# A change to a kernel

A Trainium2 kernel in Tile. Each change is traced through the code before it is run; then its result is given, and at the end why.

## The inputs

From the reference program:

~~~python
D_MODEL = 1024
BATCH = 1
SEQ = 1024
DEPTH = 1
DEC_BATCH = 1
DEC_SEQ = 1024
PAST_LEN = 128
N_META = 16
GRID_W = 64
HEAD_DIM = 64
N_Q_HEADS = 8
N_KV_HEADS = 2
ATTN_WIDTH = N_Q_HEADS * HEAD_DIM
KV_WIDTH = N_KV_HEADS * HEAD_DIM
LRU_WIDTH = D_MODEL - ATTN_WIDTH
LRU_BLOCKS = 8
LRU_BLOCK_W = LRU_WIDTH // LRU_BLOCKS
IN_WIDTH = ATTN_WIDTH + 2 * KV_WIDTH + 2 * LRU_WIDTH
CONV_W = 4
CONV_LEFT = 2
LRU_C = 8.0
ROPE_AXIS_DIM = HEAD_DIM // 2
ROPE_THETA = 10000.0
Q_BLOCK = 128
FFN_HIDDEN = -(-8 * D_MODEL // (3 * 256)) * 256
EPS = 1e-6
kernel_name = "hymba_griffin_axial_gqa_encoder"
_drawn_inputs = setup_inputs
def setup_inputs(seed: int = 0) -> dict:
    key = jax.random.key(seed)
    ks = jax.random.split(key, 24)
    f32 = jnp.float32
    nrm = lambda k, shape, scale: scale * jax.random.normal(k, shape, f32)
    gain = lambda k, shape: 1.0 + 0.02 * jax.random.normal(k, shape, f32)
    u = jax.random.uniform(ks[14], (DEPTH, 2, LRU_WIDTH), f32, minval=0.9, maxval=0.999)
    s = u ** (1.0 / LRU_C)
    lru_lam = jnp.log(s) - jnp.log1p(-s)
    return {
        "x_prompt": jax.random.normal(ks[0], (BATCH, SEQ, D_MODEL), f32),
        "x_sample": jax.random.normal(ks[1], (DEC_BATCH, DEC_SEQ, D_MODEL), f32),
        "meta_tokens": nrm(ks[2], (N_META, D_MODEL), 1.0),
        "norm_mix_g": gain(ks[3], (DEPTH, D_MODEL)),
        "w_in": nrm(ks[4], (DEPTH, D_MODEL, IN_WIDTH), D_MODEL ** -0.5),
        "q_norm_g": gain(ks[5], (DEPTH, HEAD_DIM)),
        "k_norm_g": gain(ks[6], (DEPTH, HEAD_DIM)),
        "conv_w": nrm(ks[7], (DEPTH, CONV_W, LRU_WIDTH), CONV_W ** -0.5),
        "conv_b": nrm(ks[8], (DEPTH, LRU_WIDTH), 0.01),
        "lru_w_a": nrm(ks[9], (DEPTH, 2, LRU_BLOCKS, LRU_BLOCK_W, LRU_BLOCK_W), LRU_BLOCK_W ** -0.5),
        "lru_b_a": nrm(ks[10], (DEPTH, 2, LRU_WIDTH), 0.01),
        "lru_w_x": nrm(ks[11], (DEPTH, 2, LRU_BLOCKS, LRU_BLOCK_W, LRU_BLOCK_W), LRU_BLOCK_W ** -0.5),
        "lru_b_x": nrm(ks[12], (DEPTH, 2, LRU_WIDTH), 0.01),
        "lru_lam": lru_lam,
        "attn_out_g": gain(ks[15], (DEPTH, ATTN_WIDTH)),
        "lru_out_g": gain(ks[16], (DEPTH, LRU_WIDTH)),
        "w_out": nrm(ks[17], (DEPTH, D_MODEL, D_MODEL), D_MODEL ** -0.5),
        "norm_ffn_g": gain(ks[18], (DEPTH, D_MODEL)),
        "w_gate_up": nrm(ks[19], (DEPTH, D_MODEL, 2 * FFN_HIDDEN), D_MODEL ** -0.5),
        "w_down": nrm(ks[20], (DEPTH, FFN_HIDDEN, D_MODEL), FFN_HIDDEN ** -0.5),
        "final_norm_g": gain(ks[21], (D_MODEL,)),
    }
def setup_inputs(seed=0):
    import zlib
    import numpy as np
    out = dict(_drawn_inputs(seed))
    spreads = {}
    factors = {'q_norm_g': 4.66,
     'k_norm_g': 4.675,
     'lru_b_a': 21.95,
     'lru_b_x': 8.0,
     'attn_out_g': 14.993,
     'lru_out_g': 15.025,
     'norm_ffn_g': 5.18,
     'final_norm_g': 7.489}
    for name, (base, spread) in spreads.items():
        noise = np.random.default_rng([zlib.crc32(name.encode()), seed]).standard_normal(out[name].shape)
        drawn = base * np.exp(spread * noise) if base else spread * noise
        out[name] = __import__('jax').numpy.asarray(drawn.astype(out[name].dtype))
    for name, factor in factors.items():
        out[name] = (out[name] * factor).astype(out[name].dtype)
    return out
~~~

## The kernel

This version passes the check below. Parts that the changes do not touch are left out, as marked.

~~~python
import itertools
from contextlib import ExitStack
import concourse.bass as bass
import concourse.tile as tile
from concourse import mybir
from concourse._compat import with_exitstack
from concourse.masks import make_identity
F32 = mybir.dt.float32
F32R = mybir.dt.float32r
AF = mybir.ActivationFunctionType
ALU = mybir.AluOpType
AX = mybir.AxisListType
PSUM = bass.MemoryType.PSUM
P = 128
D = 1024
KD = D // P
NT = 1024
TT = NT // P
# ... lines 19 to 41 left out
class Engine:
# ... lines 43 to 61 left out
    def __getattr__(self, op):
        fn = getattr(self.eng, op)
        def emit(*args, **kw):
# ... lines 65 to 70 left out
            ins = [a for a in aps if not any(a is o for o in aps[:1])]
# ... lines 72 to 103 left out
class Plan:
# ... lines 105 to 141 left out
    def ready(self, ins, outs):
        t = 0.0
        for aps, k in ((ins, 0), (outs, 1)):
            for ap in aps:
# ... lines 146 to 149 left out
                if d is None:
# ... lines 151 to 176 left out
    def spawn(self, g, wait=0.0):
        self.tasks.append([self.now + wait, g])
        return g
    def tick(self, us=0.0):
        self.now += us
        for e in list(self.tasks):
            if e[0] <= self.now + 1e-6:
                end, self.end = self.end, 0.0
                self.depth += 1
                try:
                    wait = next(e[1])
                    e[0] = max(self.now + 0.05, self.end - self.LEAD) if wait is None else self.now + wait
# ... lines 189 to 192 left out
    def live(self, *gs):
        return any(e[1] is g for e in self.tasks for g in gs)
# ... lines 195 to 206 left out
def hymba_kernel(ctx, tc, ins, outs, dbg=None):
# ... lines 208 to 212 left out
    spawn, tick, live, wait_for, finish, drain = (
        plan.spawn, plan.tick, plan.live, plan.wait_for, plan.finish, plan.drain)
    sb = ctx.enter_context(tc.tile_pool(name="sb", bufs=1))
    ctx.enter_context(tc.manual_schedule())
    def slot(tag, shape, dt=F32, name=None):
        if tag == "rope":
            return sm.tile(shape, dt, tag=tag, name=name, bufs=1)
        return sb.tile(shape, dt, tag=tag, name=name or tag)
    def fv(ap):
        return ap.bitcast(F32)
    def dump(name, ap):
        if dbg is not None and name in dbg:
# ... lines 225 to 229 left out
    negh = sb.tile([P, TT], F32, name="negh")
    dve.memset(negh, -0.5)
    sm = ctx.enter_context(tc.tile_pool(name="sm", bufs=4))
    ps = ctx.enter_context(tc.tile_pool(name="ps", bufs=1, space=PSUM))
    dr = ctx.enter_context(tc.tile_pool(name="dr", bufs=1, space=bass.MemoryType.DRAM))
    ropeC = {n: sb.tile([P, TT, HD], F32, name="ropeC" + n) for n in "qk"}
    ropeS = {n: sb.tile([P, TT, HD], F32, name="ropeS" + n) for n in "qk"}
# ... lines 237 to 252 left out
    def setup_rope(T_, arena):
# ... lines 254 to 263 left out
        for nm, g, scale in (("k", gk_b, 1.0), ("q", gq_b, 0.125)):
# ... lines 265 to 269 left out
            pool.tensor_tensor(ropeC[nm], rc, gs[:, None, :].to_broadcast([P, TT, HD]), ALU.mult)
            yield
            gv = gs.rearrange("p (a b c) -> p a b c", a=2, b=2)
            for a in range(2):
                for b in range(2):
                    c0 = a * 32 + b * 16
                    pool.tensor_tensor(
                        ropeS[nm][:, :, c0:c0 + 16],
                        rs[:, :, c0:c0 + 16],
                        gv[:, a, 1 - b, :][:, None, :].to_broadcast([P, TT, 16]),
# ... lines 280 to 315 left out
    def rstd(src_ss, n, width, cols=1):
        ms = sm.tile([P, cols], F32, tag=f"ms{cols}", name="ms")
        pool.tensor_scalar(ms[:n], src_ss, 1.0 / width, EPS, ALU.mult, ALU.add)
        r = sm.tile([P, cols], F32, tag=f"rs{cols}", name="rs")
        pool.tensor_tensor(r[:n], ms[:n], negh[:n, :cols], ALU.pow)
        return r
    class WStream:
# ... lines 323 to 339 left out
        def split(self, hi=None, lo=None):
# ... lines 341 to 345 left out
            hi = slot(f"wh{(i + self.odd) % 2}", [P, 4, 256], F32R, name="whi") if hi is None else hi
            lo = slot(f"wl{(i + self.odd) % 2}", [P, 4, 256], F32R, name="wlo") if lo is None else lo
# ... lines 348 to 375 left out
    S_K, S_C, S_CH, S_CL, S_XIN, S_GW, S_GR = (f"s{i}" for i in range(10, 17))
    w_in = ins["w_in"][0]
    w_out = ins["w_out"][0]
    def norm_task(src, dst, g_b, n):
        ss = sm.tile([P, 1], F32, tag="ss", name="ss")
        act.activation(dst[:n], src[:n], AF.Square, accum_out=ss[:n])
        yield
        r = rstd(ss[:n], n, D)
        yield
        dve.scalar_tensor_tensor(dst[:n], src[:n], r[:n], g_b[:n], ALU.mult, ALU.mult)
    def trans_half(mk, xn, xs, c0, n, hf, later=False):
# ... lines 387 to 396 left out
        if later:
            return spawn(evac())
# ... lines 399 to 412 left out
    def p1_begin(T, b):
# ... lines 414 to 429 left out
        T.g = sm.tile([P, D], F32, tag="rope", name="gmix", bufs=1)
# ... lines 431 to 436 left out
    def xload(T, t):
        T.xt[t] = slot(XT_TAGS[t % 4], [P, D], name="xt")
        sync.dma_start(out=T.xt[t], in_=T.x[t * P:(t + 1) * P, :])
    def xnorm(T, t):
        T.xn[t] = slot(XN_TAGS[t % 4], [P, D], name="xn")
        yield from norm_task(T.xt.pop(t), T.xn[t], T.g, P)
        if t + 4 < TT:
            xload(T, t + 4)
    def xload_all(T, ts):
        for t in ts:
            if t in (4, 5):
                if t == 4:
                    T.xv = slot("V", [P, 2, D], name="xv")
                T.xn[t] = T.xv[:, t - 4]
            else:
                T.xn[t] = slot((S_CH, S_CL, "s2", "s3", None, None, S_XIN, S_GW)[t], [P, D], name="xn")
            sync.dma_start(out=T.xn[t], in_=T.x[t * P:(t + 1) * P, :])
    def xnorm_all(T, ts, mk):
        for t in ts:
            ss = sm.tile([P, 2], F32, tag="ssf", name="ssx")
# ... lines 457 to 461 left out
            r = rstd(ss[:, 0:1], P, D)
# ... lines 463 to 466 left out
    def xtrans_all(T, hf, ts, mk, gap):
        for t in ts:
# ... lines 469 to 474 left out
    def p1(T, b):
# ... lines 476 to 486 left out
        def next_t():
            t = last_t.get(T.tset[(T.ti + 1) % len(T.tset)])
            return 0.0 if t is None else plan.last.get(t.name, 0.0) - plan.now
# ... lines 490 to 493 left out
        ktok = slot(S_K, [P, TT, P], name="ktok")
        vst = slot("V", [P, TT, NKV, P], F32R, name="vst")
        qtok = []
        def norm_rope(ps, dst, C, S, nt, H, tmp, done, then=None):
# ... lines 498 to 503 left out
            ss = sm.tile([P, nt * H], F32, tag=f"ssh{nt * H}", name="ssh")
# ... lines 505 to 549 left out
        def q_ropes():
            while (0, 0) not in r_done or b == 0 and live(rp):
                yield
            yield from q_rope(0, 0, rope_tmp(lambda: slot(S_GR, [P, D], name="ropet")))
            while live(*lru_tasks):
                yield
            for qc, t, j in ((1, 0, 0), (0, 2, 6), (1, 2, 13), (0, 4, 20), (1, 4, 27), (0, 6, 35), (1, 6, 43)):
                while (qc, t) not in r_done or T.n_sub < j:
                    yield
                yield from q_rope(qc, t, rope_tmp(lambda: sm.tile([P, D], F32, tag="rope", name="ropet", bufs=1)))
# ... lines 560 to 566 left out
        def kv_meta_post(kp):
# ... lines 568 to 575 left out
            ss = sm.tile([P, NKV], F32, tag="ssh2", name="ssh")
# ... lines 577 to 592 left out
        def q_mm(qc, wbase, order, ready):
            banks = []
            for kh in range(2):
                wh, wl = ws.take(wbase + kh)
                for t in range(TT):
# ... lines 598 to 603 left out
                    if t % 2 == 1 and kh == 1:
# ... lines 605 to 607 left out
                        spawn(q_post(banks[i], t - 1, qc))
# ... lines 609 to 679 left out
        def lru_task(ct):
            while b == 0 and live(lr):
                yield
            live_c[ct] = spawn(conv_task(ct))
# ... lines 684 to 702 left out
            for i, (d, c0, c1) in enumerate([(0, 0, NM), (0, NM, NM + 512), (0, NM + 512, L),
# ... lines 704 to 712 left out
                live_g[ct].append(spawn(gate_task(ct, d, c0, c1)))
# ... lines 714 to 724 left out
            rec = sm.tile([P, NT], F32, tag="rope", name="rec", bufs=1)
# ... lines 726 to 740 left out
            live_f[ct] = spawn(fwd())
            live_r[ct] = spawn(rev())
# ... lines 743 to 760 left out
        class LruMM:
# ... lines 762 to 783 left out
            def evac(self, ai):
# ... lines 785 to 789 left out
                if lin:
# ... lines 791 to 797 left out
                    if c1 == L:
                        lru_tasks.append(spawn(lru_task(ct)))
                else:
# ... lines 801 to 803 left out
                    live_z.setdefault(ct, []).append(spawn(gelu_task(ct, o, c0 - NM)))
# ... lines 805 to 807 left out
            def rest(self, pins=range(NPIN)):
# ... lines 809 to 811 left out
                for ais in (pins, range(NPIN, NPIN + 2)):
                    for kh in range(2):
                        for ai in ais:
                            self.piece(ai, kh)
                        if kh == 0 and ais is not pins:
# ... lines 817 to 835 left out
        def kv_mm(t, tag, w, tmp):
# ... lines 837 to 841 left out
            r_tasks.append(spawn(kv_post(kp, t, 1, lambda n: (tmp[:, 0], tmp[:, 1]))))
        if b == 0:
# ... lines 844 to 846 left out
            xmn = slot(S_GR, [P, D], name="xmn")
            second = (wx[:, 0], wx[:, 1]), (wx[:, 2], wx[:, 3])
            xm = spawn(xm_task(), 5.0)
            early = spawn(split_task(second), 18.0)
            setup = slot(S_Z[3], [P, 1024], name="setup")
            rp, lr = spawn(setup_rope(T, setup)), spawn(setup_lru(setup), 20.0)
# ... lines 853 to 858 left out
            nx.append(spawn(xnorm(T, 1)))
            for t in range(1, TT + 1):
                if t + 1 < TT:
                    nx.append(spawn(xnorm(T, t + 1)))
# ... lines 863 to 869 left out
                for hf in range(2):
                    next(kv, None)
                    if t < TT:
# ... lines 873 to 890 left out
            r_tasks.append(spawn(kv_meta_post(mp)))
        else:
            second = [tuple(slot(tag, [P, 4, 256], F32R, name="wkv") for tag in tags)
                      for tags in (("s6", "s7"), ("s3", "s5"))]
            early = spawn(split_task(second))
            mm0 = LruMM(0, first)
        mm0.rest(() if b == 0 else range(NPIN))
        if b == 1:
            finish(early)
            ktmp = sm.tile([P, 4, 2, P], F32, tag="rope", name="kropet", bufs=1)
            for t in range(TT):
# ... lines 902 to 906 left out
        T.n_kv = TT
# ... lines 908 to 928 left out
        def h_task():
            while live(T.k_task, *lru_tasks):
                yield
            T.h = slot("H", [P, TT, D], name="h")
            for t in range(TT):
# ... lines 934 to 963 left out
        T.ropes = spawn(q_ropes())
# ... lines 965 to 972 left out
        for kh, t in T.q1:
            if t == 0:
                T.k_task = spawn(k_prep())
                spawn(h_task())
            if t == TT - 1:
                break
        T.z_task = spawn(z_task())
# ... lines 980 to 983 left out
    def attention(T, b):
# ... lines 985 to 1016 left out
        def out_l():
# ... lines 1018 to 1026 left out
            spawn(splits((0, 1)))
            while live(T.z_task) or plan.ready([T.zs[:]], []) > plan.now:
                yield
            sp = bank("d1", [P, TT, 2], "sp")
            for t in range(TT):
                pe.matmul(sp[:, t, :], lhsT=T.zs[:, t * P:(t + 1) * P], rhs=ones2, start=True, stop=True)
            ssl = sm.tile([P, TT], F32, tag="ssl", name="ssl")
            dve.tensor_copy(ssl, sp[:, :, 0])
            rl = rstd(ssl, P, LW, TT)
            for ck in range(4):
# ... lines 1037 to 1040 left out
                for t in range(TT):
# ... lines 1042 to 1045 left out
                if ck < 2:
                    spawn(splits((ck + 2,)))
                if ck == 2:
                    T.wa_task = spawn(wa_task())
        pt_b = []
        p_tags = [S_GR, "s4", "s5", "s6"]
# ... lines 1052 to 1068 left out
        def wa_task():
            raws = [wa_raw(0), wa_raw(1)]
            for i in range(4):
                hf, pr = divmod(i, 2)
                while T.n_l < (3 * TT + 4, 4 * TT)[hf]:
# ... lines 1074 to 1107 left out
        def rowmax(j):
            nm_t[j] = sm.tile([P, 1], F32, tag="m3", name="m3")
            dve.tensor_reduce(nm_t[j], S[:, :, :347], AX.XY, ALU.max, negate=True)
        def expo(j):
# ... lines 1112 to 1114 left out
            ssum = sm.tile([P, 1], F32, tag="ssum", name="ssum")
            act.activation(pt.rearrange("p (a b) -> p a b", a=3), S[:, :, :347], AF.Exp, bias=nm, accum_out=ssum)
            p_t[j] = (pt, ssum)
        def normalise(j):
            pt, ssum = p_t[j]
            r = sm.tile([P, 1], F32, tag="rsum", name="rsum")
# ... lines 1121 to 1156 left out
        def pv(hd):
# ... lines 1158 to 1163 left out
            for k in range(TT):
                for s in range(2):
                    pe.matmul(o, lhsT=vst[:, k, v, :], rhs=pt_b[u][:, s, k, :], start=(k == 0 and s == 0),
                              stop=(k == TT - 1 and s == 1))
# ... lines 1168 to 1177 left out
        def a_prep(qb):
            while T.n_l < (3 + qb % 2) * TT or T.a_done < qb - 1 or T.n_at < qb * NH + 4:
# ... lines 1180 to 1202 left out
        def out_a(qb):
            ah, al = a_t[qb]
            rs = []
            def ra(s):
                if not rs:
# ... lines 1208 to 1213 left out
                    ssa = sm.tile([P, 2], F32, tag="ssa", name="ssa")
# ... lines 1215 to 1238 left out
        T.hd = dr.tile([P, TT, D], F32, name=f"hd{b}")
        T.ad = dr.tile([P, 2, 2, NHT // 2, 512], F32, name=f"ad{b}")
        def x2norm(t, g2):
# ... lines 1242 to 1245 left out
            x2[t] = slot(X2S[t], [P, D], name="x2n")
# ... lines 1247 to 1250 left out
        def x2norms():
            g2 = []
            for t in range(TT):
                spawn(x2norm(t, g2))
            while T.a_done < 1 or live(T.ropes):
                yield
            g = sm.tile([P, D], F32, tag="rope", name="gffn", bufs=1)
# ... lines 1258 to 1269 left out
        def x_alloc(n, tags, at=0, both=None):
            tl = both if both is not None else slot(tags[0], [P, 2, 4, 512], F32R, name="x" + n)
# ... lines 1272 to 1283 left out
        def x_side():
# ... lines 1285 to 1322 left out
            for q in range(4):
                b11, b21, b12, b22 = blocks(q)
                t23 = slot(("s6", "s2")[q % 2], [P, 2, 512], name="t23")
# ... lines 1326 to 1343 left out
        ffn_t = spawn(ffn_start())
        spawn(x2norms())
        for qb in range(4):
            spawn(a_prep(qb))
# ... lines 1348 to 1355 left out
        for j in range(-1, NSUB + 2):
# ... lines 1357 to 1364 left out
            if j == 2:
                assert next(T.q1, None) is None
                pt_b.extend(slot(t, [P, 2, TT, 256], F32R, name="pt") for t in T.xb)
# ... lines 1368 to 1398 left out
        for step in filler:
            tick()
            if next(T.side, False) is False and step is False:
                plan.idle()
        T.out_done = True
        while not T.x_go:
            if next(T.side) is False:
# ... lines 1406 to 1409 left out
    def ffn_stream(T, b):
# ... lines 1411 to 1413 left out
        trun_tags = ("s4", "s6", S_XIN, S_C, "s2", S_GW)
# ... lines 1415 to 1432 left out
        L0, L1 = slice(0, 512), slice(512, D)
# ... lines 1434 to 1440 left out
        for c in range(NC):
            items.append((("P5", c), [P, 2, 512], [(lambda r: r.rearrange("p a b -> p (a b)"), rows(2 * c, slice(0, D)))]))
# ... lines 1443 to 1471 left out
        def prep_gu(p, t):
# ... lines 1473 to 1483 left out
            if src is None:
# ... lines 1485 to 1554 left out
        def prep(n):
            while T.n_prep2 < len(T.units):
# ... lines 1557 to 1561 left out
                if T.before_prep(u) is False:
# ... lines 1563 to 1571 left out
    def ffn(T, b, nxt):
# ... lines 1573 to 1580 left out
        def bank(s, i, name):
            tag = PB[s][i]
            return mk_d([P, 512], name) if tag is None else ps.tile([P, 512], F32, tag=tag, name=name)
# ... lines 1584 to 1614 left out
        def gu_unit(p, t):
            xn = dict(GU)[p]
            if p == "P1":
# ... lines 1618 to 1621 left out
                pu = slot(("s6", S_GR)[t % 2], [P, 2, 512], name="p1u2")
# ... lines 1623 to 1653 left out
                if n == 2 and half == 0:
                    v.a = slot("s5", [P, 2, 512], name="act")
                if n == 2:
                    act.activation(v.a[:, half], bk, AF.Tanh, scale=0.5)
                    dve.scalar_tensor_tensor(v.a[:, half], v.a[:, half], 1.0, bk, ALU.add, ALU.mult)
                elif n == 3:
                    dve.scalar_tensor_tensor(v.a[:, half], v.a[:, half], 0.5, bk, ALU.mult, ALU.mult)
            if n == 1:
                T.b12_free = True
            if n == 3:
                sync.dma_start(out=T.ad[:, :, 0, 0, :], in_=v.a)
        xa, xb = T.xa, T.xb
        def a_load(i, j, c0, tile, at, n):
            sync.dma_start(out=tile[:, at:at + n], in_=T.ad[:, i - 1, j - 1, c0:c0 + n, :])
            for c in range(n):
                A[i, j, c0 + c] = tile[:, at + c]
        last = NHT - 1
        hold = {}
        def gu_hook(p, t):
            if t == last - 1 and p == "P7":
                T.trun_tile(0)
            if t < last:
                return
            if p == "P1":
                a_load(1, 1, 0, slot(xb[0], [P, 8, 512], name="aA"), 0, 8)
                T.trun_tile(2)
            elif p == "P6":
                hold["B"] = slot(xb[1], [P, 8, 512], name="aB")
                a_load(1, 1, 8, hold["B"], 0, 2)
            elif p == "P2":
                hold["C"] = slot(xa[0], [P, 8, 512], name="aC")
                T.trun_tile(4)
            elif p == "P7":
                hold["D"] = slot(xa[1], [P, 8, 512], name="aD")
            elif p == "P5":
                v4 = slot("V", [P, 4, 512], name="aV")
                w, s7 = (slot(x, [P, 2, 512], name="aS") for x in (f"wl{b}", "s7"))
                hold["V"] = v4
                a_load(1, 2, 0, w, 0, 2)
                a_load(1, 2, 2, s7, 0, 2)
            elif p == "P3":
                for c in (6, 8, 10):
                    T.trun_tile(c)
                a_load(1, 1, 10, hold["B"], 2, 1)
                k4, s5 = (slot(x, [P, 2, 512], name="aS") for x in (S_K, "s5"))
                a_load(1, 2, 4, k4, 0, 2)
                a_load(1, 2, 6, s5, 0, 1)
                a_load(1, 2, 7, hold["V"], 0, 4)
                h = T.h = slot("H", [P, TT, D], name="h")
                for t_ in range(TT):
                    sync.dma_start(out=h[:, t_, :], in_=T.hd[:, t_, :])
                a_load(2, 2, 0, hold["C"], 0, 8)
                a_load(2, 2, 8, hold["B"], 3, 3)
                a_load(2, 1, 0, hold["D"], 0, 8)
                a_load(2, 1, 8, hold["B"], 6, 2)
                a_load(2, 1, 10, s5, 1, 1)
        C = {"P1": ((1, 1, 1), (1, 2, 1), (2, 1, 1), (2, 2, 1)), "P2": ((1, 1, 1),), "P3": ((1, 2, 1),),
             "P4": ((2, 1, -1),), "P5": ((1, 2, 1), (2, 2, 1)), "P6": ((1, 2, 1), (2, 1, 1), (2, 2, 1)),
             "P7": ((2, 1, 1), (2, 2, 1))}
        adds = []
        banks = {}
        def add(p, q, i, l, sign, bk):
            hs = T.h[:, 2 * q + i - 1, (l - 1) * 512:l * 512]
            dve.tensor_tensor(hs, hs, bk, ALU.add if sign > 0 else ALU.subtract)
        def dn_unit(p, c):
            n = DN.index(p)
            if c == 0:
                banks[n] = [bank(n % 2, q, "dn") for q in range(4)]
            (sh, sl), (th, tl) = ops.pop(("dn", p, c))
            due = -(-len(adds) // (NC - c)) if p != "P3" else min(2, len(adds))
            for q in range(4):
                mm3(banks[n][q], sh[:, q], sl[:, q], th, tl, c == 0, c == NC - 1)
                if q % 2 and due:
                    due -= 1
                    adds.pop(0)()
            if c == NC - 1:
                assert not adds
                for q in range(4):
                    for i, l, sign in C[p]:
                        adds.append(lambda q=q, i=i, l=l, sign=sign, bk=banks[n][q]: (add(p, q, i, l, sign, bk), T.h_adds.add((p, q, i, l))))
# ... lines 1734 to 1740 stand in the diff
            h = T.h
            ss = ssf[t]
            pool.tensor_tensor(ss[:, 0:1], ss[:, 0:1], ss[:, 1:2], ALU.add)
            r = rstd(ss[:, 0:1], P, D)
            yield
            for cs_ in (slice(0, 512), slice(512, D)) if nxt is None and t == TT - 2 else (slice(0, D),):
                dve.scalar_tensor_tensor(h[:, t, cs_], h[:, t, cs_], r, gf_b[:, cs_], ALU.mult, ALU.mult)
                sync.dma_start(out=out[t * P:(t + 1) * P, cs_], in_=h[:, t, cs_])
            yield
        ssf = {}
        XORD, XN_T = (0, 2, 3, 4, 5, 1), ("s4", "s6", S_XIN, S_C, "s2", S_GW)
        def nxt_begin():
            p1_begin(nxt, b + 1)
            junk = slot(S_GR, [P, D], name="junk")
            sync.dma_start(out=nxt.g, in_=bcast_rows(ins["norm_mix_g"][0]))
            for i, t in enumerate(XORD):
                nx_load(t, i)
            xs_alloc(nxt, 0)
            xs_alloc(nxt, 1)
            nxt.xdone = set()
            nxt.nx = [spawn(nx_norm(XORD[i::2], junk), 4.0 + i) for i in range(2)]
            nxt.tr = spawn(nx_trans(junk))
        def nx_load(t, i):
            nxt.xn[t] = slot(XN_T[i], [P, D], name="xn")
            sync.dma_start(out=nxt.xn[t], in_=nxt.x[t * P:(t + 1) * P, :])
        def nx_norm(ts, junk):
            for t in ts:
                ss = sm.tile([P, 1], F32, tag="ss", name="ss")
                act.activation(junk, nxt.xn[t], AF.Square, accum_out=ss)
                yield
                r = rstd(ss, P, D)
                yield
                dve.scalar_tensor_tensor(nxt.xn[t], nxt.xn[t], r, nxt.g, ALU.mult, ALU.mult)
                yield
                nxt.xdone.add(t)
        def nx_trans(junk):
            while not T.d_free:
                yield
            for t in XORD + (6, 7):
                while t not in nxt.xdone:
                    yield
                for hf in range(2):
                    while mk_d.wait() > 0.1:
                        yield mk_d.wait()
                    trans_half(mk_d, nxt.xn[t], nxt.xs, NM + t * P, P, hf)
                    yield 0.6
                if t in (0, 2):
                    nx_load(6 + t // 2, XORD.index(t))
                if t == 2:
                    nxt.nx.append(spawn(nx_norm((6, 7), junk), 3.0))
        T.d_free = False
        cur = [0]
        def need(name, n):
            while T.x_in[name] < n:
                next(side)
        guards = {("gu", "P1", 1): ("T4", 1), ("gu", "P6", 1): ("T1", 1), ("gu", "P2", 1): ("T1", 2)}
        def before_prep(u):
            if u in guards:
                if u == units[cur[0]]:
                    need(*guards[u])
                elif T.x_in[guards[u][0]] < guards[u][1]:
                    return False
            if u[0] == "dn" and u[1] == "P1":
                return (1, 1, u[2]) in A
            if nxt is not None and u[0] == "dn":
                if u[1:] == ("P6", NC - 3):
                    T.no_rope = True
                if u[1:] == ("P3", 1):
                    nxt_begin()
            return True
        T.before_prep = before_prep
        def finals(ts, need, junk):
            for t in ts:
# ... lines 1814 to 1822 stand in the diff
                for _ in side:
                    pass
            T.prep_ops(n)
            assert T.n_prep2 > n
            if p in FIRST:
                gu_first(p)
            elif kind == "gu":
                gu_unit(p, i)
                gu_hook(p, i)
            else:
                dn_unit(p, i)
                if p == "P3" and not T.d_free and not adds:
                    T.d_free = True
                    if nxt is None:
# ... lines 1837 to 1842 stand in the diff
        if nxt is not None:
            nxt.ws.load()
            nxt.ws.load()
            nxt.ws.split()
            nxt.ws.split()
            nxt.ws.load()
            nxt.ws.load()
            finish(nxt.tr)
            gf_b = slot(S_GR, [P, D], name="gfin")
            sync.dma_start(out=gf_b, in_=bcast_rows(ins["final_norm_g"]))
# ... lines 1853 to 1859 stand in the diff
    for b, T in enumerate(trunks):
        T.ffn_begin = lambda T=T, b=b: ffn_stream(T, b)
    T = trunks[0]
    p1_begin(T, 0)
    xload(T, 0)
    sync.dma_start(out=T.g, in_=bcast_rows(ins["norm_mix_g"][0]))
    T.ws.load()
    T.ws.load()
    xload(T, 1)
    T.xm = slot(S_C, [P, D], name="xm")
    sync.dma_start(out=T.xm[:NM], in_=ins["meta_tokens"])
    for t in range(2, 4):
        xload(T, t)
    T.nx = [spawn(xnorm(T, 0))]
    finish(T.nx[0])
    T.ws.split()
    T.ws.load()
    for b in range(2):
        p1(trunks[b], b)
        attention(trunks[b], b)
        ffn(trunks[b], b, trunks[1] if b == 0 else None)
_INS = ['meta_tokens', 'norm_mix_g', 'w_in', 'q_norm_g', 'k_norm_g', 'conv_w', 'conv_b',
        'lru_w_a', 'lru_b_a', 'lru_w_x', 'lru_b_x', 'lru_lam', 'attn_out_g', 'lru_out_g', 'w_out',
        'norm_ffn_g', 'w_gate_up', 'w_down', 'final_norm_g']
def rope_tables():
    import numpy as np
    freqs = 10000.0 ** (-np.arange(0, 32, 2, dtype=np.float64) / 32.0)
    t = np.arange(NT)
    row = (t // 64)[:, None] * freqs
    col = (t % 64)[:, None] * freqs
    c = np.concatenate([np.cos(row), np.cos(row), np.cos(col), np.cos(col)], axis=1)
    s = np.concatenate([-np.sin(row), np.sin(row), -np.sin(col), np.sin(col)], axis=1)
    return np.stack([c, s]).astype(np.float32)
def build(inputs, dbg_shapes=None):
    import numpy as np
    import concourse.bacc as bacc
    nc = bacc.Bacc("TRN2", target_bir_lowering=False, num_devices=1)
    arrays, ins = {}, {}
    def put(name, a):
        a = np.ascontiguousarray(a)
        arrays[name] = a
        return nc.dram_tensor(name, a.shape, mybir.dt.from_np(a.dtype), kind="ExternalInput").ap()
    xs = [put("in_x_prompt", inputs["x_prompt"]), put("in_x_sample", inputs["x_sample"])]
    ins["x"] = [a[0] for a in xs]
    for n in _INS:
        ins[n] = put("in_" + n, inputs[n])
    ins["rope"] = put("in_rope", rope_tables())
    outs = [nc.dram_tensor(f"out_{i}", (1, NT, D), F32, kind="ExternalOutput").ap()[0] for i in range(2)]
    dbg = {n: nc.dram_tensor(n, s, F32, kind="ExternalOutput").ap() for n, s in (dbg_shapes or {}).items()}
    with tile.TileContext(nc) as tc:
        hymba_kernel(tc, ins, outs, dbg)
    return nc, arrays
def kernel(**inputs):
    from concourse.bass_utils import run_bass_kernel_spmd
    nc, arrays = build(inputs)
    r = run_bass_kernel_spmd(nc, [arrays], core_ids=[0])
    return tuple(r.results[0][f"out_{i}"] for i in range(2))
~~~

## The check

Each version is built for the chip and then run in the instruction-level simulator with its race detector on. The run must end, and the outputs must be finite and agree with the reference within bounds. A version can fail by a data race, a semaphore race, a deadlock, NaN or inf, wrong values, a read of memory that it has not written, or a refusal by the build. The simulator fills memory that was never written with NaN and refuses most reads of bytes that still belong to an earlier tile. Tile gives a tile its slot at its first write; tiles of one tag take their slots in the order in which the code first writes them, while other ready work may be reordered; a deadlock over slots is found when the kernel is built.

## Change 1, to the kernel above

~~~diff
--- before.py
+++ after.py
@@ -1734,7 +1734,7 @@
         T.h_adds = set()
         def final_sq(t, hf, junk):
             if hf == 0:
-                ssf[t] = sm.tile([P, 2], F32, tag="ssf", name="ssf")
+                ssf[t] = sm.tile([P, 2], F32, tag="ssf" if nxt is not None or t % 2 else "sse", name="ssf")
             cs_ = slice(hf * 512, hf * 512 + 512)
             act.activation(junk[:, cs_], T.h[:, t, cs_], AF.Square, accum_out=ssf[t][:, hf:hf + 1])
         def final(t):
@@ -1814,9 +1814,14 @@
                 while not need(t):
                     yield
                 for hf in range(2):
-                    final_sq(t, hf, junk)
+                    if hf or t not in ssf:
+                        final_sq(t, hf, junk)
                 yield
                 yield from final(t)
+        def lefts(ts, junk):
+            for t in ts:
+                final_sq(t, 0, junk)
+                yield
         for n, (kind, p, i) in enumerate(units):
             cur[0] = n
             if n == len(FIRST) + 5:
@@ -1837,6 +1842,8 @@
                         gf_b = slot(S_GR, [P, D], name="gfin")
                         sync.dma_start(out=gf_b, in_=bcast_rows(ins["final_norm_g"]))
                         odd = spawn(finals(range(1, TT, 2), lambda t: True, slot("s4", [P, D], name="junk")), 3.0)
+                        junk = slot("s6", [P, D], name="junk")
+                        spawn(lefts(range(0, TT, 2), junk), 14.0)
         while adds:
             adds.pop(0)()
             tick()
@@ -1853,7 +1860,7 @@
             junk = slot("s2", [P, D], name="junk")
             nxt.after = spawn(finals(range(TT), lambda t: True, junk), 4.0)
         else:
-            spawn(finals(range(0, TT, 2), lambda t: True, slot("s6", [P, D], name="junk")))
+            spawn(finals(range(0, TT, 2), lambda t: True, junk))
             drain()
         st.close()
     trunks = [Trunk(), Trunk()]
~~~

### Trace

1. The hunks, in order.
- Hunk 1, `final_sq`: the `[P, 2]` F32 tile `ssf[t]` takes tag `"ssf"` when `nxt is not None or t % 2`, else the new tag `"sse"`, in pool `sm` (`bufs=4`).
- Hunk 2a, `finals`: half 0 is skipped when `t` is already in `ssf`.
- Hunk 2b: new task `lefts(ts, junk)` calls `final_sq(t, 0, junk)` per tile; it reads `T.h[:, t, 0:512]`, writes `junk[:, 0:512]` and `ssf[t][:, 0:1]`.
- Hunk 3, `nxt is None` branch: `junk` (tag `"s6"`) is created inside the unit loop, and `lefts(range(0, TT, 2), junk)` is spawned with delay 14.0.
- Hunk 4: the even `finals` reuses that `junk`.
No PSUM bank or explicit semaphore is touched.

2. Trunk b = 0 (`nxt` set). The tag stays `"ssf"`. `ssf = {}` is fresh per `ffn` call and `lefts` is not spawned, so `t not in ssf` holds at hf = 0 for t = 0, 4 and 7 alike. Both halves run as before; this trunk is unaltered.

3. Slots of `"sse"`, trunk b = 1. `TT = NT // P` = 8, so `lefts` covers t = 0, 2, 4, 6: four tiles, four slots from `bufs=4`. All four can be live until `final(t)` reads them, with none waiting for a release. Odd tiles 1, 3, 5, 7 keep `"ssf"`, also four. Could an even tile be allocated twice? If the even `finals` reached tile t before `lefts`, it would create `ssf[t]`, and `lefts` would then overwrite `ssf[t]` through `if hf == 0`, making a fifth `"sse"` tile whose column 1 is unwritten. That turns on the modelled clock. The spawn fires at the first P3 unit with `not adds`. P6 has three entries in `C`, times four q, 12 adds; `due = min(2, len(adds))` for P3, popped at q = 1 and 3, so they are gone after c = 5. `NC` is left out; `T.trun_tile(c)` for c up to 10 and chunk indices up to 10 suggest 11, leaving c = 6..10, five units of four `mm3` calls at 512 columns. The duration the plan gives them is in lines left out. The even `finals` is spawned only after the loop and the `while adds` block, so if those units exceed 14.0 plus four short steps, `lefts` is complete by then; the printed lines do not settle this.

4. Is the left half final when `lefts` reads it? `add` writes `T.h[:, 2 * q + i - 1, (l - 1) * 512:l * 512]`. Even tiles are i = 1, the left half is l = 1. In `C`, the pair (1, 1) occurs in P1 and P2 only. P3 is `((1, 2, 1),)`: even tiles, columns 512..1023. The guard `p == "P3" and not T.d_free and not adds` means all earlier adds are already traced, and `assert not adds` at each `c == NC - 1` covers every earlier product. The order `DN` is left out, but the odd `finals` starts at this same point with `need` always true, and odd tiles receive P1, P4, P5, P6, P7; the `NC - 3` guard on P6 and `("P3", 1)` place P3 after P6, and the trailing `while adds` takes the last adds. With P3 last, P2 precedes it, and t = 0, 2, 4, 6 have complete left halves.

5. Neighbours of the new ACT reads. The DVE adds of P3 write columns 512..1023 of the same rows, disjoint bytes from the read of 0..511; both go through the tile `T.h`, whose accesses Tile tracks in traced order. `final(t)` scales `h[:, t, cs_]` in place, but is traced after both `final_sq` calls for t, provided step 3 holds. On ACT, the odd `finals` write their own junk (`"s4"`) and `"ssf"` tiles, so no bytes are shared.

6. The sum. `lefts` writes `ssf[t][:, 0:1]`; the even `finals` at hf = 1 runs since `hf` is true and writes `[:, 1:2]` after `while adds` has traced the P3 adds. `pool.tensor_tensor(ss[:, 0:1], ss[:, 0:1], ss[:, 1:2], ALU.add)` then reads two written columns. The instruction form is unchanged: ACT Square, SBUF to SBUF, F32 `accum_out`.

7. The earlier claim on `"s6"`. Pool `sb` has `bufs=1`, so the first write of `junk` waits for the release of the previous `"s6"` tile, and the `slot` call for `junk` now falls inside P3. Which tile holds `"s6"` then? `trun_tags = ("s4", "s6", S_XIN, S_C, "s2", S_GW)`, and `T.trun_tile` is called with 0, 2, 4, 6, 8, 10: six tiles, pairing `"s4"` with chunks 0..1 and `"s6"` with chunks 2..3. The body is left out. On that pairing, the spawn point lies after c = 5, so both chunk pairs have been consumed by P3; for b = 0, `nxt_begin` retakes the same six tags (`XN_T`) already at the preparation of `("P3", 1)`, which indicates these tiles are dead by P3. The `a_load` tiles in `gu_hook` use `xb`, `xa`, `"V"`, `wl{b}`, `"s7"`, `S_K`, `"s5"`; `xa` and `xb` are left out, and none printed is `"s6"`. `pu` on `"s6"` belongs to the gu phase, before any dn unit. No printed line uses an older `"s6"` tile after the spawn, so no slot cycle shows.

8. The name `junk`. It is a local of `ffn`, assigned in the loop on the `nxt is None` path; `T.d_free` is set on that path, and `gf_b` and `odd` depend on the same branch. It is bound before hunk 4 reads it. `final_sq` and `finals` take `junk` as parameters, and `nxt_begin` has its own local. `junk` is only written: left half by `lefts`, right half by `finals`.

9. Space. `"sse"` adds four slots of 8 bytes, padded to a small size per partition; `"s6"` is not resized. The total cannot be formed from the printed lines.

10. Weighing. No printed line shows a certain fault. The riskiest new access is the early read of `T.h[:, t, 0:512]`, closed by `"P3": ((1, 2, 1),)` together with the `not adds` guard. The four `"sse"` tiles match `bufs=4`. What remains possible rests on unseen lines: `lefts` starting too late (step 3, unwritten column or wrong sum), then a live `"s6"` holder (step 7, deadlock), then space. The forecast is a pass.

Verdict before the run: it passes the check (chance of passing: 80 in 100).

### Result

The version read memory that it had not written, or went out of bounds.

~~~text
RuntimeError: Attempt to read data for sbuf tensor ssf_21791 (id: 2149) accessed memory that's uninitialized
~~~

## Trying a fix

Step 3 found this: `ssf_21791` (id 2149) is likely the fifth `"sse"` tile, named `ssf`, whose column 1 `final` reads unwritten. A repair must let whichever task comes first own `ssf[t]`; testing inside `lefts` holds for any clock, which retuning 14.0 would not.

~~~diff
--- before.py
+++ after.py
@@ -1821,5 +1821,6 @@
         def lefts(ts, junk):
             for t in ts:
-                final_sq(t, 0, junk)
+                if t not in ssf:
+                    final_sq(t, 0, junk)
                 yield
         for n, (kind, p, i) in enumerate(units):
~~~

With the test, each even tile is allocated once: `lefts` skips a tile that `finals` already holds, and `finals` skips half 0 of one that `lefts` holds. Both columns are then written before `final` adds them, and `lefts` never squares a row already scaled. Four `"sse"` tiles fit `bufs=4`, and no space is added. The remaining risk is a second fault behind the first, such as the early claim on `"s6"`; the build got past its slot check, so a pass is expected. Chance of passing: 90 in 100.

The patched version passed the check.

The run confirms that testing in `lefts` suffices. The test changes the program only where the entry already exists, so the even `finals` came first for at least one even tile; the run does not show which one, and the patched version was not run on a chip. "A repair must" is too strict: an even `finals` that waits for `lefts` to end would also stop the rebind. The patch cures the fault and orders nothing extra. Left halves that `finals` reaches first lose the early start. "the fifth `"sse"` tile" is a guess: a rebind for t = 0 could make the second. Which tile it was rests on left-out durations.

## Why change 1 failed

The tile bound at `ss = ssf[t]` needs both columns written; this rule comes from the code. Before the change only `finals` called `final_sq`, once per half per tile, so nothing rebound the entry. In change 1 `lefts` rebound an entry after `finals` had filled both columns, and `final` then read the new tile, whose column 1 was unwritten.

A chip would be harmed, by the code: the order is fixed at trace time, and stray SBUF bytes would enter `rstd` for the 128 rows of that tile (not run).

The trace in hindsight. Step 3 described the mechanism, then left it at "if those units exceed 14.0 plus four short steps". Step 6 assumed the good order ("reads two written columns"), step 8 did too ("left half by `lefts`, right half by `finals`", though `finals` writes both halves for a tile it reaches first), and step 10 ranked the `T.h` read above it and counted four `"sse"` tiles, although a rebind makes one more.

An estimate was available. `FFN_HIDDEN` is 11 × 256, supporting `NC` = 11. Five units of four `mm3` calls, likely three matmuls each, make 60. The Trainium skill, "TensorE: Matmul & The Clock Gate", gives about 216 ns per warm 512-column bf16 matmul: roughly 13 µs if these matmuls run at that rate (the printed split tiles are `F32R`, which may run at another rate), under 14.0 if the delay counts microseconds. The plan's own costs are left out, but this estimate left no margin, and `lefts` visibly lacked the guard.

Step 3 leaves out when the rebind hurts: only between the `yield` in `finals` and `ss = ssf[t]`. Step 7's `"s6"` suspicion is no fault in the check: the patched version keeps that early `junk`.

To carry over. When a new delayed task can create an entry of a shared tile dictionary that another task also creates and reads, check that both creators test for the entry, or that a wait orders them. If only a spawn delay orders them, estimate the work traced in between and compare it with the delay.
